# A change to a kernel

A Trainium2 kernel in Tile for eight cores. Each change is traced through the code before it is run; then its result is given, and at the end why.

## The inputs

From the reference program:

~~~python
D_MODEL = 1024
BATCH = 1
SEQ = 256
DEPTH = 1
NORM_EPS = 1e-5
ATT_HEAD_DIM = 128
ATT_HEADS_PER_GROUP = 4
DILATED_GROUPS = ((128, 1), (512, 4), (2048, 16))
N_ATT_GROUPS = len(DILATED_GROUPS)
N_ATT_HEADS = N_ATT_GROUPS * ATT_HEADS_PER_GROUP
ATT_OUT_WIDTH = ATT_HEADS_PER_GROUP * ATT_HEAD_DIM
REL_BUCKETS = 32
REL_MAX_DIST = 2048
RET_HEADS = 4
RET_DK = 128
RET_DV = 256
RET_CHUNK = 128
ROPE_BASE = 10000.0
PROJ_SPLITS = (
    N_ATT_HEADS * ATT_HEAD_DIM, N_ATT_HEADS * ATT_HEAD_DIM, N_ATT_HEADS * ATT_HEAD_DIM,
    RET_HEADS * RET_DK, RET_HEADS * RET_DK,
    RET_HEADS * RET_DV, RET_HEADS * RET_DV,
    D_MODEL, D_MODEL,
)
PROJ_WIDTH = sum(PROJ_SPLITS)
PROJ_OFFSETS = tuple(int(v) for v in np.cumsum(PROJ_SPLITS)[:-1])
N_EXPERTS = 32
TOP_K = 4
D_EXPERT = 1024
SWIGLU_LIMIT = 7.0
SWIGLU_ALPHA = 1.702
MOE_BLOCK = 256
kernel_name = "hybrid_dilated_retention_moe_block"
_drawn_inputs = setup_float32
def setup_float32(seed: int = 0) -> dict:
    key = jax.random.key(0)
    ks = jax.random.split(key, 16)
    D = D_MODEL
    nrm = jax.random.normal
    ret_w = RET_HEADS * RET_DV
    return {
        "x": nrm(ks[0], (BATCH, SEQ, D), jnp.float32),
        "norm_mix_g": 1.0 + 0.02 * nrm(ks[1], (DEPTH, D), jnp.float32),
        "w_in": nrm(ks[2], (DEPTH, D, PROJ_WIDTH), jnp.float32) * D ** -0.5,
        "rel_bias": 0.5 * nrm(ks[3], (REL_BUCKETS, N_ATT_HEADS), jnp.float32),
        "w_att_branch": nrm(ks[4], (DEPTH, ATT_OUT_WIDTH, D), jnp.float32) * ATT_OUT_WIDTH ** -0.5,
        "w_ret_branch": nrm(ks[5], (DEPTH, ret_w, D), jnp.float32) * ret_w ** -0.5,
        "w_out": nrm(ks[6], (DEPTH, D, D), jnp.float32) * D ** -0.5,
        "norm_ffn_g": 1.0 + 0.02 * nrm(ks[7], (DEPTH, D), jnp.float32),
        "w_router": nrm(ks[8], (DEPTH, D, N_EXPERTS), jnp.float32) * D ** -0.5,
        "b_router": 0.01 * nrm(ks[9], (DEPTH, N_EXPERTS), jnp.float32),
        "w1": nrm(ks[10], (DEPTH, N_EXPERTS, D, 2 * D_EXPERT), jnp.float32) * D ** -0.5,
        "b1": 0.01 * nrm(ks[11], (DEPTH, N_EXPERTS, 2 * D_EXPERT), jnp.float32),
        "w2": nrm(ks[12], (DEPTH, N_EXPERTS, D_EXPERT, D), jnp.float32) * D_EXPERT ** -0.5,
        "b2": 0.01 * nrm(ks[13], (DEPTH, N_EXPERTS, D), jnp.float32),
        "norm_final_g": 1.0 + 0.02 * nrm(ks[14], (D,), jnp.float32),
    }
def setup_float32(seed=0):
    import zlib
    import numpy as np
    out = dict(_drawn_inputs(seed))
    spreads = {}
    factors = {'b1': 8.0, 'b2': 8.0, 'norm_final_g': 2.874}
    for name, (base, spread) in spreads.items():
        noise = np.random.default_rng([zlib.crc32(name.encode()), seed]).standard_normal(out[name].shape)
        drawn = base * np.exp(spread * noise) if base else spread * noise
        out[name] = jnp.asarray(drawn.astype(out[name].dtype))
    for name, factor in factors.items():
        out[name] = (out[name] * factor).astype(out[name].dtype)
    return out
def setup_inputs():
    return {k: jnp.asarray(v).astype(jnp.bfloat16) for k, v in setup_float32(0).items()}
~~~

## The kernel

This version passes the check below. Parts that the changes do not touch are left out, as marked.

~~~python
import math
from contextlib import ExitStack
import numpy as np
import concourse.bass as bass
import concourse.tile as tile
from concourse import mybir
F32 = mybir.dt.float32
BF = mybir.dt.bfloat16
ALU = mybir.AluOpType
ACTF = mybir.ActivationFunctionType
AX = mybir.AxisListType
GROUPS = [list(range(8))]
CORES = ("core_a", "core_b", "hbm")
CAP = 64
NA, NB = 6, 3
DEPTH = 3
EPS = 1e-5
def input_shard_spec():
    return {
        "w_out": (None, None, CORES),
        "w_router": (None, CORES, None),
        "w1": (None, CORES, None, None),
        "b1": (None, CORES, None),
        "w2": (None, CORES, None, None),
        "b2": (None, CORES, None),
    }
def _t5_bucket(d):
    d_f = np.maximum(d, 1).astype(np.float32)
    large = 16 + (np.log(d_f / np.float32(16)) / np.float32(math.log(2048 / 16)) * np.float32(16)).astype(np.int32)
    large = np.minimum(large, 31)
    return np.where(d < 16, d, large)
def _constants():
    n = np.arange(384)
    dist = 255 - n
    onehot = np.zeros((32, 384), np.float32)
    b = _t5_bucket(np.maximum(dist, 0))
    onehot[b, n] = 1.0
    mask = np.zeros((3, 384), np.float32)
    for g, (span, dil) in enumerate(((128, 1), (512, 4), (2048, 16))):
        ok = (dist >= 0) & (dist <= span) & (dist % dil == 0)
        mask[g] = np.where(ok, 0.0, -1e30)
    inv = np.float32(10000.0) ** (-np.arange(0, 128, 2, dtype=np.float32) / np.float32(128))
    ang = np.arange(256, dtype=np.float32)[:, None] * inv[None].astype(np.float32)
    rope = np.stack([np.cos(ang), np.sin(ang)], 1).astype(np.float32)
    lg = np.log(1.0 - 2.0 ** (-5.0 - np.arange(4, dtype=np.float32))).astype(np.float32)
    return onehot, mask, rope, lg.reshape(1, 4)
def kernel(tc, ins, outs):
    nc = tc.nc
    out = outs[0]
    onehot_np, mask_np, rope_np, lg_np = _constants()
    c_onehot = nc.inline_tensor(onehot_np, name="c_onehot")
    c_mask = nc.inline_tensor(mask_np, name="c_mask")
    c_rope = nc.inline_tensor(rope_np, name="c_rope")
    c_lg = nc.inline_tensor(lg_np, name="c_lg")
    u_dram = nc.dram_tensor("u_scratch", [3, 384], BF)
    pid = nc.partition_id()
    odd = pid % 2
    j = pid // 2
    x_d = ins["x"]
    w_in = ins["w_in"][0]
    w1, w2 = ins["w1"][0], ins["w2"][0]
    V, S, G, T = nc.vector, nc.scalar, nc.gpsimd, nc.tensor
    SYNC = mybir.DependencyInfo(mybir.DependencyClass.Sync, mybir.DependencyReason.SCHED_ONLY)
    with ExitStack() as outer:
        keep = outer.enter_context(tc.tile_pool(name="keep", bufs=1))
        ring_a = outer.enter_context(tc.tile_pool(name="ring_a", bufs=NA))
        left = ExitStack()
        right = ExitStack()
        p1 = left.enter_context(tc.tile_pool(name="p1", bufs=1))
        pj = right.enter_context(tc.tile_pool(name="pj", bufs=1, side="right"))
        work = right.enter_context(tc.tile_pool(name="work", bufs=1, side="right"))
        xt = p1.tile([128, 2, 1024], BF, name="xt")
        xv = x_d[0].rearrange("(t p) d -> p t d", p=128)
        nc.sync.dma_start(out=xt[:], in_=xv)
        vec = pj.tile([80, 128], BF, name="vec")
        G.dma_start(out=vec[64:72, :], in_=ins["norm_mix_g"][0].rearrange("(k p) -> k p", p=128))
        G.dma_start(out=vec[72:80, :], in_=ins["norm_ffn_g"][0].rearrange("(k p) -> k p", p=128))
        G.dma_start(out=vec[0:64, :], in_=ins["b1"][0].rearrange("e (m p) -> (e m) p", p=128))
        win = pj.tile([128, 8, 1152], BF, name="win")
        V.memset(win[:, :, 768:1152], 0.0)
        wv = w_in.rearrange("(k p) n -> p k n", p=128)
        odd_off = [4608, 5120, 5632, 5760, 6656, 6784]
        for b in range(9):
            a = (b // 3) * 1536 + (b % 3) * 512
            dst = win[:, :, b * 128 : (b + 1) * 128]
            if b < 6:
                step = 128 if b < 2 else 256
                off = a + j * 128 + odd * (odd_off[b] - a) + odd * j * (step - 128)
                nc.sync.dma_start(out=dst, in_=wv[:, :, bass.ds(off, 128)])
            else:
                nc.sync.dma_start(out=dst, in_=wv[:, :, bass.ds(a + j * 128, 128)], cond=(odd == 0))
        wg = pj.tile([128, 8, 256], BF, name="wg")
        for i in range(2):
            nc.sync.dma_start(
                out=wg[:, :, i * 128 : (i + 1) * 128], in_=wv[:, :, bass.ds(7680 + 1024 * i + pid * 128, 128)]
            )
        wb = pj.tile([128, 2, 1024], BF, name="wb")
        G.memset(wb[:], 0.0)
        nc.sync.dma_start(out=wb[:, 0, :], in_=ins["w_att_branch"][0][bass.ds(j * 128, 128), :], cond=(odd == 0))
        nc.sync.dma_start(
            out=wb[:],
            in_=ins["w_ret_branch"][0][bass.ds(j * 256, 256), :].rearrange("(a p) n -> p a n", p=128),
            cond=(odd == 1),
        )
        wout = p1.tile([128, 8, 128], BF, name="wout")
        nc.sync.dma_start(out=wout[:], in_=ins["w_out"][0].rearrange("(k p) n -> p k n", p=128))
        onehot = pj.tile([32, 384], BF, name="onehot")
        G.dma_start(out=onehot[:], in_=c_onehot[:, :])
        rel3 = pj.tile([32, 3], BF, name="rel3")
        rv4 = ins["rel_bias"].rearrange("b (g h) -> b g h", g=3)
        G.dma_start(out=rel3[:].unsqueeze(2), in_=rv4[:, :, bass.ds(j, 1)])
        maskc = pj.tile([3, 384], F32, name="maskc")
        G.dma_start(out=maskc[:], in_=c_mask[:, :])
        rope = pj.tile([128, 2, 2, 64], F32, name="rope")
        G.dma_start(out=rope[:], in_=c_rope[:, :, :].rearrange("(t p) s f -> p t s f", p=128))
        lgt = pj.tile([128, 1], F32, name="lgt")
        G.dma_start(out=lgt[:], in_=c_lg[:, bass.ds(j, 1)].partition_broadcast(128))
        xo = p1.tile([128, 2, 128], BF, name="xo")
        wr = p1.tile([128, 32], BF, name="wr")
        br = p1.tile([128, 32], BF, name="br")
        b2t = keep.tile([4, 1024], BF, name="b2t")
        gfin = keep.tile([128, 128], BF, name="gfin")
        wtiles = []
        wdmas = []
        rings = [ring_a]
        def wdma(out_ap, in_ap):
            d = nc.sync.dma_start(out=out_ap, in_=in_ap)
            if len(wdmas) >= DEPTH:
                tc.add_manual_dep(d.ins, wdmas[-DEPTH].ins.name, SYNC, reason="weight stream depth")
            wdmas.append(d)
        def load_w(n):
            e, r = divmod(n, 3)
            t = rings[-1].tile([128, 8192], BF, name="wt", tag="wt")
            if r < 2:
                v = t[:].rearrange("p (k h n) -> p k h n", k=8, h=2)
                src = w1[e].rearrange("(k p) (h n) -> p k h n", p=128, h=2)
                for kk in range(2):
                    for h in range(2):
                        wdma(
                            v[:, 4 * kk : 4 * kk + 4, h, :],
                            src[:, 4 * kk : 4 * kk + 4, h, r * 512 : (r + 1) * 512],
                        )
            else:
                v = t[:].rearrange("p (k n) -> p k n", k=8)
                src = w2[e].rearrange("(k p) n -> p k n", p=128)
                for kk in range(4):
                    wdma(v[:, 2 * kk : 2 * kk + 2, :], src[:, 2 * kk : 2 * kk + 2, :])
            wtiles.append(v)
        ident = keep.tile([128, 128], BF, name="ident")
        anti = pj.tile([128, 128], BF, name="anti")
        ltri = p1.tile([128, 128], BF, name="ltri")
        ones = keep.tile([128, 128], BF, name="ones")
        V.memset(ones[:], 1.0)
        G.affine_select(ident[:], ones[:], [[-1, 128]], ALU.is_equal, 0.0, base=0, channel_multiplier=1)
        mhalf = keep.tile([128, 2], F32, name="mhalf")
        V.memset(mhalf[:], -0.5)
        lnscale = pj.tile([128, 1], F32, name="lnscale")
        V.memset(lnscale[:], float(-0.5 * math.log(128.0)))
        vpid = nc.vector.partition_id()
        par = pj.tile([128, 8], F32, name="par")
        role = pj.tile([128, 2], F32, name="role")
        G.iota(par[:], [[1, 8]], base=0, channel_multiplier=0, allow_small_or_imprecise_dtypes=True)
        pidf = pj.tile([128, 1], F32, name="pidf")
        V.tensor_copy(pidf[:], par[:, bass.ds(vpid % 2, 1)])
        V.tensor_scalar(role[:, 0:1], pidf[:], -1.0, 1.0, ALU.mult, ALU.add)
        V.tensor_scalar(role[:, 1:2], pidf[:], 0.5, None, ALU.mult)
        def rsqrt_mean(dst, ssq, n):
            V.tensor_scalar(dst, ssq, 1.0 / n, EPS, ALU.mult, ALU.add)
            G.tensor_tensor(dst, dst, mhalf[: dst.shape[0], : dst.shape[1]], ALU.pow)
        def exchange(dst, src, **pattern):
            with tc.collective(replica_groups=GROUPS, shared_outs=[dst[:]], sems=1) as cc:
                inc = cc.remote_dma_broadcast_einops(dst[:], src, remote_sem=cc.sems[0], **pattern)
                cc.wait_inc(cc.sems[0], inc, acquire=[dst[:]])
        gT = keep.tile([4, 2, 128], BF, name="gT")
        PgT = keep.tile([128, 4, 256], BF, name="PgT")
        xg = keep.tile([128, 8, 4 * CAP], BF, name="xg")
        vecT = keep.tile([128, 80], F32, name="vecT")
        x2o = keep.tile([128, 2, 128], F32, name="x2o")
        iota64 = p1.tile([128, CAP], F32, name="iota64")
        with tc.psum_pool(name="ps", bufs=1) as ps:
            ssq = pj.tile([128, 2], F32, name="ssq")
            h = pj.tile([128, 2, 1024], BF, name="h")
            junk = work.tile([128, 1024], BF, name="junk")
            S.activation(junk[:], xt[:, 0, :], ACTF.Square, accum_out=ssq[:, 0:1])
            junkv = work.tile([128, 1024], BF, name="junkv")
            V.scalar_tensor_tensor(
                junkv[:], xt[:, 1, :], 1.0, xt[:, 1, :], ALU.mult, ALU.mult, accum_out=ssq[:, 1:2]
            )
            rs1 = pj.tile([128, 2], F32, name="rs1")
            rsqrt_mean(rs1[:], ssq[:], 1024)
            for t in range(2):
                V.tensor_scalar(h[:, t, :], xt[:, t, :], rs1[:, t : t + 1], None, ALU.mult)
            tpv = ps.tile([128, 80], BF, name="tpv", tag="tp", bufs=2)
            T.transpose(tpv[:], vec[:], ident[:80, :80])
            V.tensor_copy(vecT[:], tpv[:])
            hT = pj.tile([128, 8, 256], BF, name="hT")
            for k in range(8):
                tp = ps.tile([128, 2, 128], BF, name="tp", tag="tp", bufs=2)
                for t in range(2):
                    T.transpose(tp[:, t, :], h[:, t, k * 128 : (k + 1) * 128], ident[:])
                tpf = tp[:].rearrange("p t q -> p (t q)")
                if k % 2 == 0:
                    S.activation(hT[:, k, :], tpf, ACTF.Copy, scale=vecT[:, 64 + k : 65 + k])
                else:
                    V.tensor_scalar(hT[:, k, :], tpf, vecT[:, 64 + k : 65 + k], None, ALU.mult)
            G.affine_select(anti[:], ones[:], [[1, 128]], ALU.is_equal, 0.0, base=-127, channel_multiplier=1)
            ups = ps.tile([3, 384], F32, name="ups", tag="a", bufs=2)
            T.matmul(ups[:], rel3[:], onehot[:], start=True, stop=True)
            ub = pj.tile([3, 384], BF, name="ub")
            V.tensor_tensor(ub[:], ups[:], maskc[:], ALU.add)
            G.dma_start(out=u_dram[:, :], in_=ub[:])
            tz = pj.tile([128, 3, 256], BF, name="tz")
            G.dma_start(out=tz[:], in_=bass.AP(u_dram, 0, [[1, 128], [384, 3], [1, 256]]))
            ij = work.tile([128, 2, 256], F32, name="ij")
            G.iota(ij[:], [[-128, 2], [1, 256]], base=0, channel_multiplier=-1, allow_small_or_imprecise_dtypes=True)
            dec = pj.tile([128, 2, 256], F32, name="dec")
            S.activation(dec[:], ij[:], ACTF.Exp, bias=lnscale[:], scale=lgt[:])
            G.affine_select(dec[:], dec[:], [[-128, 2], [1, 256]], ALU.is_ge, 0.0, base=0, channel_multiplier=-1)
            G.affine_select(ltri[:], ones[:], [[1, 128]], ALU.is_gt, 0.0, base=0, channel_multiplier=-1)
# ... lines 220 to 230 left out
            qk = pj.tile([128, 6, 256], BF, name="qk")
            def att_block(m):
                pp = ps.tile([128, 256], F32, name="pp", tag="a", bufs=2)
                for k in range(8):
                    T.matmul(pp[:], win[:, k, m * 128 : (m + 1) * 128], hT[:, k, :], start=k == 0, stop=k == 7)
                if m % 2 == 0:
                    S.activation(qk[:, m, :], pp[:], ACTF.Copy, scale=128**-0.5 if m < 3 else 1.0)
                else:
                    V.tensor_scalar(qk[:, m, :], pp[:], 128**-0.5 if m < 3 else 1.0, None, ALU.mult)
            rqk = ps.tile([128, 2, 256], F32, name="rqk", tag="b")
# ... lines 241 to 248 left out
            qkr = pj.tile([128, 2, 2, 64, 2], BF, name="qkr")
            cosb, sinb = rope[:, :, 0, :], rope[:, :, 1, :]
            for s in range(2):
                t1, t2 = r5[:, :, s, :, 0], r5[:, :, s, :, 1]
                for o, (c1, c2, op) in enumerate(((cosb, sinb, ALU.subtract), (sinb, cosb, ALU.add))):
                    ta = work.tile([128, 2, 64], F32, name="ta", bufs=2)
                    tb = work.tile([128, 2, 64], F32, name="tb", bufs=2)
# ... lines 256 to 260 left out
            qkT = pj.tile([128, 2, 256], BF, name="qkT")
            for s in range(2):
                tp = ps.tile([128, 2, 128], BF, name="tpr", tag="tp", bufs=2)
# ... lines 264 to 266 left out
            vr = pj.tile([128, 2, 256], BF, name="vr")
            gr = pj.tile([128, 2, 256], F32, name="gr")
            sg = pj.tile([128, 2, 256], F32, name="sg")
            for t in range(2):
                pp = ps.tile([128, 512], F32, name="pvg", tag="a", bufs=2)
# ... lines 272 to 277 left out
            sT = pj.tile([128, 2, 256], BF, name="sT")
            for t in range(2):
                pp = ps.tile([128, 256], F32, name="prs", tag="a", bufs=2)
# ... lines 281 to 284 left out
            pret = ps.tile([128, 2, 256], F32, name="pret", tag="b")
# ... lines 286 to 288 left out
            mv = pj.tile([128, 2, 2], F32, name="mv")
            for t in range(2):
                st = work.tile([128, 6], F32, name="st", bufs=2)
                V.bn_stats(st[:], pret[:, t, :])
                V.bn_aggr(mv[:, t, :], st[:])
            rv = pj.tile([128, 2], F32, name="rv")
# ... lines 295 to 297 left out
            retT = pj.tile([128, 2, 256], BF, name="retT")
            for t in range(2):
                rn = work.tile([128, 256], F32, name="rn", bufs=2)
                V.tensor_scalar(rn[:], pret[:, t, :], mv[:, t, 0:1], rv[:, t : t + 1], ALU.subtract, ALU.mult)
                rb = work.tile([128, 256], BF, name="rb", bufs=2)
                V.tensor_tensor(rb[:], rn[:], sg[:, t, :], ALU.mult)
                tp = ps.tile([128, 2, 128], BF, name="tpo", tag="tp", bufs=2)
# ... lines 305 to 307 left out
            va = pj.tile([128, 2, 384], BF, name="va")
            for t in range(2):
                pp = ps.tile([128, 384], F32, name="pv", tag="a", bufs=2)
# ... lines 311 to 313 left out
            comb = pj.tile([128, 256], BF, name="comb")
            for t in (1, 0):
                nk = 128 * (t + 1)
                sc = ps.tile([128, 3, 256], F32, name="sc", tag="sc")
# ... lines 318 to 329 left out
                mx = work.tile([128, 1], F32, name="mx", bufs=2)
                V.tensor_reduce(mx[:], sc[:, :, :nk], AX.XY, ALU.max, negate=True)
                pe = work.tile([128, 3, 256], F32, name="pe", bufs=2)
                den = work.tile([128, 1], F32, name="den", bufs=2)
                S.activation(pe[:, :, :nk], sc[:, :, :nk], ACTF.Exp, bias=mx[:], accum_out=den[:])
                V.reciprocal(den[:], den[:])
                pn = work.tile([128, 3, 256], BF, name="pn", bufs=2)
                V.tensor_scalar(pn[:, :, :nk], pe[:, :, :nk], den[:], None, ALU.mult)
                po = ps.tile([128, 128], F32, name="po", tag="a", bufs=2)
                n_mm = 3 * (t + 1)
                pTs = []
                for s in range(t + 1):
                    tp = ps.tile([128, 3, 128], BF, name="tpp", tag="tp", bufs=2)
                    for g in range(3):
                        T.transpose(tp[:, g, :], pn[:, g, s * 128 : (s + 1) * 128], ident[:])
                    pT = work.tile([128, 3, 128], BF, name="pT", bufs=3)
# ... lines 346 to 361 left out
                V.scalar_tensor_tensor(
# ... lines 363 to 366 left out
                    ALU.mult,
                    ALU.add,
                )
            sgate = pj.tile([128, 2, 256], F32, name="sgate")
            for i in range(2):
                pp = ps.tile([128, 256], F32, name="pg", tag="a", bufs=2)
                for k in range(8):
                    T.matmul(pp[:], wg[:, k, i * 128 : (i + 1) * 128], hT[:, k, :], start=k == 0, stop=k == 7)
                S.activation(sgate[:, i, :], pp[:], ACTF.Tanh, scale=0.5)
            V.tensor_scalar(sgate[:], sgate[:], 0.5, 0.5, ALU.mult, ALU.add)
            for n in range(NA):
                load_w(n)
            pay1 = pj.tile([128, 8, 256], BF, name="pay1")
            got1 = pj.tile([128, 8, 256], BF, name="got1")
            for m in range(8):
                pp = ps.tile([128, 256], F32, name="pbr", tag="a", bufs=2)
                T.matmul(pp[:], wb[:, 1, m * 128 : (m + 1) * 128], retT[:, 1, :], start=True, stop=False)
                T.matmul(pp[:], wb[:, 0, m * 128 : (m + 1) * 128], comb[:], start=False, stop=True)
                if m % 2 == 0:
                    V.tensor_copy(pay1[:, m, :], pp[:])
                else:
                    S.copy(pay1[:, m, :], pp[:])
            exchange(
                got1, pay1[:].rearrange("p s f -> p (s f)"),
                rearrange="R p (S f) -> S p R f", sizes={"S": 8},
            )
            pa = ps.tile([128, 256], F32, name="pa", tag="a", bufs=2)
            pr = ps.tile([128, 256], F32, name="pr", tag="b")
            for k in range(4):
                T.matmul(pa[:], ident[:], got1[:, 2 * k, :], start=k == 0, stop=k == 3)
            for k in range(4):
                T.matmul(pr[:], ident[:], got1[:, 2 * k + 1, :], start=k == 0, stop=k == 3)
            m1 = work.tile([128, 256], F32, name="m1")
            V.tensor_tensor(m1[:], pa[:], sgate[:, 0, :], ALU.mult)
            m2 = work.tile([128, 256], F32, name="m2")
            V.tensor_tensor(m2[:], pr[:], sgate[:, 1, :], ALU.mult)
            pay2 = pj.tile([128, 256], BF, name="pay2")
            V.tensor_tensor(pay2[:], m1[:], m2[:], ALU.add)
            right.close()
            p3 = left.enter_context(tc.tile_pool(name="p3", bufs=1))
            work = left.enter_context(tc.tile_pool(name="work3", bufs=1))
            hf = p3.tile([128, 2, 1024], BF, name="hf")
            pos = p3.tile([128, 2, 4], F32, name="pos")
            mo = p3.tile([128, 2, 4], F32, name="mo")
            go = p3.tile([128, 2, 4], F32, name="go")
            rings.append(outer.enter_context(tc.tile_pool(name="ring_b", bufs=NB, side="right", reuse_waits="tile")))
            for n in range(NA, NA + NB):
                load_w(n)
            got2 = p3.tile([128, 8, 256], BF, name="got2")
            exchange(got2, pay2[:], repeat="R p f -> S p R f")
            pay3 = p3.tile([128, 194], F32, name="pay3")
            pay3b = pay3[:, 0:128].bitcast(BF)
            p3f = pay3[:, 128:194]
            got3 = p3.tile([128, 8, 194], F32, name="got3")
            got3b = got3[:, :, 0:128].bitcast(BF)
            xoT = work.tile([128, 256], F32, name="xoT")
            tp = ps.tile([128, 2, 128], BF, name="tpx", tag="tp", bufs=2)
            for t in range(2):
                T.transpose(tp[:, t, :], xo[:, t, :], ident[:])
            V.tensor_copy(xoT[:], tp[:].rearrange("p t q -> p (t q)"))
            gfo = work.tile([128, 1], F32, name="gfo")
            V.tensor_copy(gfo[:], vecT[:, bass.ds(vpid + 72, 1)])
            wrf = work.tile([128, 32], F32, name="wrf")
            V.tensor_scalar(wrf[:], wr[:], gfo[:], None, ALU.mult)
            pdT = ps.tile([128, 256], F32, name="pdT", tag="b")
            for k in range(8):
                T.matmul(pdT[:], wout[:, k, :], got2[:, k, :], start=k == 0, stop=k == 7)
            x2T = work.tile([128, 256], F32, name="x2T")
            V.tensor_tensor(x2T[:], pdT[:], xoT[:], ALU.add)
            pd = ps.tile([128, 2, 128], F32, name="pd", tag="a", bufs=2)
            for t in range(2):
# ... lines 438 to 441 left out
            pl = ps.tile([128, 2, 32], F32, name="pl", tag="a", bufs=2)
# ... lines 443 to 447 left out
            for t in range(2):
                junk2 = work.tile([128, 128], F32, name="junk2", bufs=2)
                S.activation(junk2[:], x2o[:, t, :], ACTF.Square, accum_out=p3f[:, 64 + t : 65 + t])
            exchange(got3, pay3[:], repeat="R p f -> S p R f")
            lsum = work.tile([128, 66], F32, name="lsum")
            V.tensor_reduce(lsum[:], got3[:, :, 128:194].rearrange("p r n -> p n r"), AX.X, ALU.add)
            rs2 = p3.tile([128, 2], F32, name="rs2")
            rsqrt_mean(rs2[:], lsum[:, 64:66], 1024)
            x2 = p3.tile([128, 2, 1024], F32, name="x2")
# ... lines 457 to 464 left out
            logit = work.tile([128, 2, 32], F32, name="logit")
            mask = p3.tile([128, 2, 32], F32, name="mask")
            gate = p3.tile([128, 2, 32], F32, name="gate")
            negs = work.tile([128, 2], F32, name="negs")
# ... lines 469 to 473 left out
            for t in range(2):
                m8 = work.tile([128, 8], F32, name="m8", bufs=2)
                V.max(m8[:], logit[:, t, :])
                V.memset(m8[:, 4:8], -3e38)
                rep = work.tile([128, 32], F32, name="rep", bufs=2)
# ... lines 479 to 482 left out
            mob = p3.tile([128, 2, 4], BF, name="mob")
            V.tensor_copy(mob[:], mask[:, :, bass.ds(vpid * 4, 4)])
            ppos = ps.tile([128, 2, 4], F32, name="ppos", tag="b")
# ... lines 486 to 489 left out
            P = p3.tile([128, 2, 4, CAP], BF, name="P")
            def build_p():
                for t in range(2):
                    for e in range(4):
                        V.tensor_scalar(
                            P[:, t, e, :],
                            iota64[:],
                            pos[:, t, e : e + 1],
                            mo[:, t, e : e + 1],
                            ALU.is_equal,
                            ALU.mult,
                        )
            def gather(ps, tag, bufs):
                for k in range(8):
                    pp = ps.tile([128, 256], F32, name="pxg", tag=tag, bufs=bufs)
                    for t in range(2):
                        T.matmul(
                            pp[:],
                            hf[:, t, k * 128 : (k + 1) * 128],
                            P[:, t, :, :].rearrange("p e s -> p (e s)"),
# ... lines 510 to 512 left out
                    if k % 2 == 0:
                        S.activation(xg[:, k, :], pp[:], ACTF.Copy, scale=vecT[:, 72 + k : 73 + k])
                    else:
                        V.tensor_scalar(xg[:, k, :], pp[:], vecT[:, 72 + k : 73 + k], None, ALU.mult)
            def build_pgt(ps, tag, bufs):
                Pg = work.tile([128, 2, 4, 2, CAP], BF, name="Pg")
                for t in range(2):
                    for a in range(2):
                        V.tensor_tensor(
                            Pg[:, t, :, a, :],
                            P[:, t, :, :],
                            go[:, t, :].unsqueeze(2).to_broadcast([128, 4, CAP]),
                            ALU.mult,
                        )
                for e in range(4):
                    tp = ps.tile([128, 2, 128], BF, name="tpg", tag=tag, bufs=bufs)
                    for t in range(2):
                        T.transpose(tp[:, t, :], Pg[:, t, e, :, :].rearrange("p a s -> p (a s)"), ident[:])
                    S.copy(PgT[:, e, :], tp[:].rearrange("p t q -> p (t q)"))
            build_p()
            gather(ps, "a", 2)
            for t in range(2):
                ex = work.tile([128, 32], F32, name="ex", bufs=2)
                S.activation(ex[:], logit[:, t, :], ACTF.Exp, bias=negs[:, t : t + 1])
                gs = work.tile([128, 1], F32, name="gs", bufs=2)
# ... lines 538 to 543 left out
            gob = p3.tile([128, 2, 4], BF, name="gob")
            V.tensor_copy(gob[:], go[:])
            build_pgt(ps, "tp", 2)
            tpg = ps.tile([4, 2, 128], BF, name="tpgT", tag="tp", bufs=2)
            for t in range(2):
                T.transpose(tpg[:, t, :], gob[:, t, :], ident[:])
            V.tensor_copy(gT[:], tpg[:])
        left.close()
        tail = outer.enter_context(tc.tile_pool(name="tail", bufs=1))
        work = outer.enter_context(tc.tile_pool(name="work2", bufs=2))
        part = tail.tile([128, 2, 1024], BF, name="part")
        with tc.psum_pool(name="ps2", bufs=1) as ps:
            acc = [[ps.tile([128, 512], F32, name=f"acc{t}{h}") for h in range(2)] for t in range(2)]
            for t in range(2):
                for hh in range(2):
                    T.matmul(
                        acc[t][hh][:],
                        gT[:, t, :],
                        b2t[:, hh * 512 : (hh + 1) * 512],
                        start=True,
                        stop=False,
                        skip_group_check=True,
                    )
            state = {"n": NA + NB, "ring": 0}
            def load_next():
                if state["n"] < 12:
                    rings.append(rings[0] if state["ring"] < NA else rings[1])
                    state["ring"] = (state["ring"] + 1) % (NA + NB)
                    load_w(state["n"])
                    state["n"] += 1
            def w1_half(ps, wt, e, r, act):
                gu = ps.tile([128, 2, 4, CAP], F32, name="gu", bufs=2)
# ... lines 576 to 585 left out
                gub = work.tile([128, 2, 4, CAP], F32, name="gub")
# ... lines 587 to 594 left out
                gc = work.tile([128, 4, CAP], F32, name="gc")
                V.tensor_scalar(gc[:], gub[:, 0], 7.0, None, ALU.min)
                th = work.tile([128, 4, CAP], F32, name="th")
                S.activation(th[:], gc[:], ACTF.Tanh, scale=0.851)
                uc = work.tile([128, 4, CAP], F32, name="uc")
# ... lines 600 to 602 left out
                V.tensor_tensor(act[:, r * 4 : r * 4 + 4, :], uc[:], th[:], ALU.mult)
            def w2_part(ps, wt, e, act, py):
                for k in range(8):
                    for hh in range(2):
                        T.matmul(
                            py[hh * 64 : hh * 64 + 64, :],
                            act[:, k, :],
                            wt[:, k, hh * 512 : (hh + 1) * 512],
                            start=k == 0,
                            stop=k == 7,
                        )
            def combine(e, yb, acc, start, stop):
                for t in range(2):
                    for hh in range(2):
                        T.matmul(
                            acc[t][hh][:],
                            PgT[hh * 64 : hh * 64 + 64, e, t * 128 : (t + 1) * 128],
                            yb[hh * 64 : hh * 64 + 64, :],
                            start=start,
                            stop=stop,
                            skip_group_check=True,
                        )
            for e in range(4):
                act = work.tile([128, 8, CAP], BF, name="act")
# ... lines 627 to 629 left out
                py = ps.tile([128, 512], F32, name="py")
                w2_part(ps, wtiles[3 * e + 2], e, act, py)
                load_next()
                yb = work.tile([128, 512], BF, name="yb")
                S.copy(yb[:], py[:])
                combine(e, yb, acc, False, e == 3)
            for t in range(2):
                for hh in range(2):
                    dst = part[:, t, hh * 512 : (hh + 1) * 512]
                    if hh == 0:
                        V.tensor_copy(dst, acc[t][hh][:])
                    else:
                        S.copy(dst, acc[t][hh][:])
            redx = tail.tile([128, 8, 2, 128], BF, name="redx")
            exchange(redx, part[:], rearrange="R p t (S d) -> S p R t d", sizes={"S": 8})
            pf = ps.tile([128, 256], F32, name="pf", tag="gu", bufs=2)
            for r in range(8):
                T.matmul(
                    pf[:], ident[:], redx[:, r, :, :].rearrange("p t d -> p (t d)"), start=r == 0, stop=r == 7
                )
            yfin = work.tile([128, 2, 128], F32, name="yfin")
            V.tensor_tensor(yfin[:], pf[:].rearrange("p (t d) -> p t d", t=2), x2o[:], ALU.add)
            pay4 = tail.tile([128, 130], F32, name="pay4")
            p4f = pay4[:, 128:130]
            for t in range(2):
                junk3 = work.tile([128, 128], F32, name="junk3")
                S.activation(junk3[:], yfin[:, t, :], ACTF.Square, accum_out=p4f[:, t : t + 1])
            V.tensor_tensor(
                pay4[:, 0:128].bitcast(BF).rearrange("p (t d) -> p t d", t=2),
                yfin[:],
                gfin[:].unsqueeze(1).to_broadcast([128, 2, 128]),
                ALU.mult,
            )
            got4 = tail.tile([128, 8, 130], F32, name="got4")
            exchange(got4, pay4[:], repeat="R p f -> S p R f")
            sq = work.tile([128, 2], F32, name="sq")
            V.tensor_reduce(sq[:], got4[:, :, 128:130].rearrange("p r n -> p n r"), AX.X, ALU.add)
            rf = work.tile([128, 2], F32, name="rf")
            rsqrt_mean(rf[:], sq[:], 1024)
            yo = tail.tile([128, 2, 1024], BF, name="yo")
# ... lines 670 to 680 left out
~~~

## The check

Each version is built for the chip and then run in the instruction-level simulator with its race detector on. The run must end, and the outputs must be finite and agree with the reference within bounds. A version can fail by a data race, a semaphore race, a deadlock, NaN or inf, wrong values, a read of memory that it has not written, or a refusal by the build. The simulator fills memory that was never written with NaN and refuses most reads of bytes that still belong to an earlier tile. Tile gives a tile its slot at its first write; tiles of one tag take their slots in the order in which the code first writes them, while other ready work may be reordered; a deadlock over slots is found when the kernel is built.

## Change 1, to the kernel above

~~~diff
--- before.py
+++ after.py
@@ -1,5 +1,6 @@
 import math
 from contextlib import ExitStack
+import ml_dtypes
 import numpy as np
 import concourse.bass as bass
 import concourse.tile as tile
@@ -12,7 +13,7 @@
 GROUPS = [list(range(8))]
 CORES = ("core_a", "core_b", "hbm")
 CAP = 64
-NA, NB = 6, 3
+NA, NB = 5, 4
 DEPTH = 3
 EPS = 1e-5
 def input_shard_spec():
@@ -43,13 +44,12 @@
     ang = np.arange(256, dtype=np.float32)[:, None] * inv[None].astype(np.float32)
     rope = np.stack([np.cos(ang), np.sin(ang)], 1).astype(np.float32)
     lg = np.log(1.0 - 2.0 ** (-5.0 - np.arange(4, dtype=np.float32))).astype(np.float32)
-    return onehot, mask, rope, lg.reshape(1, 4)
+    return np.concatenate([onehot, mask]).astype(ml_dtypes.bfloat16), rope, lg.reshape(1, 4)
 def kernel(tc, ins, outs):
     nc = tc.nc
     out = outs[0]
-    onehot_np, mask_np, rope_np, lg_np = _constants()
+    onehot_np, rope_np, lg_np = _constants()
     c_onehot = nc.inline_tensor(onehot_np, name="c_onehot")
-    c_mask = nc.inline_tensor(mask_np, name="c_mask")
     c_rope = nc.inline_tensor(rope_np, name="c_rope")
     c_lg = nc.inline_tensor(lg_np, name="c_lg")
     u_dram = nc.dram_tensor("u_scratch", [3, 384], BF)
@@ -66,16 +66,34 @@
         ring_a = outer.enter_context(tc.tile_pool(name="ring_a", bufs=NA))
         left = ExitStack()
         right = ExitStack()
+        p0 = outer.enter_context(tc.tile_pool(name="p0", bufs=1))
         p1 = left.enter_context(tc.tile_pool(name="p1", bufs=1))
         pj = right.enter_context(tc.tile_pool(name="pj", bufs=1, side="right"))
         work = right.enter_context(tc.tile_pool(name="work", bufs=1, side="right"))
         xt = p1.tile([128, 2, 1024], BF, name="xt")
         xv = x_d[0].rearrange("(t p) d -> p t d", p=128)
         nc.sync.dma_start(out=xt[:], in_=xv)
-        vec = pj.tile([80, 128], BF, name="vec")
-        G.dma_start(out=vec[64:72, :], in_=ins["norm_mix_g"][0].rearrange("(k p) -> k p", p=128))
-        G.dma_start(out=vec[72:80, :], in_=ins["norm_ffn_g"][0].rearrange("(k p) -> k p", p=128))
-        G.dma_start(out=vec[0:64, :], in_=ins["b1"][0].rearrange("e (m p) -> (e m) p", p=128))
+        wdmas = []
+        def chain(d):
+            if len(wdmas) >= DEPTH:
+                tc.add_manual_dep(d.ins, wdmas[-DEPTH].ins.name, SYNC, reason="stream depth")
+            wdmas.append(d)
+        def wdma(out_ap, in_ap, **kw):
+            chain(nc.sync.dma_start(out=out_ap, in_=in_ap, **kw))
+        gB = pj.tile([128, 1024], BF, name="gB")
+        S.dma_start(out=gB[:], in_=ins["norm_mix_g"][0:1, :].partition_broadcast(128))
+        onehot = pj.tile([35, 384], BF, name="onehot")
+        S.dma_start(out=onehot[:], in_=c_onehot[:, :])
+        rel3 = pj.tile([32, 3], BF, name="rel3")
+        rv4 = ins["rel_bias"].rearrange("b (g h) -> b g h", g=3)
+        G.dma_start(out=rel3[:].unsqueeze(2), in_=rv4[:, :, bass.ds(j, 1)])
+        lgt = pj.tile([128, 1], F32, name="lgt")
+        G.dma_start(out=lgt[:], in_=c_lg[:, bass.ds(j, 1)].partition_broadcast(128))
+        vec = pj.tile([72, 128], BF, name="vec")
+        S.dma_start(out=vec[64:72, :], in_=ins["norm_ffn_g"][0].rearrange("(k p) -> k p", p=128))
+        S.dma_start(out=vec[0:64, :], in_=ins["b1"][0].rearrange("e (m p) -> (e m) p", p=128))
+        rope = pj.tile([128, 2, 2, 64], F32, name="rope")
+        S.dma_start(out=rope[:], in_=c_rope[:, :, :].rearrange("(t p) s f -> p t s f", p=128))
         win = pj.tile([128, 8, 1152], BF, name="win")
         V.memset(win[:, :, 768:1152], 0.0)
         wv = w_in.rearrange("(k p) n -> p k n", p=128)
@@ -86,48 +104,31 @@
             if b < 6:
                 step = 128 if b < 2 else 256
                 off = a + j * 128 + odd * (odd_off[b] - a) + odd * j * (step - 128)
-                nc.sync.dma_start(out=dst, in_=wv[:, :, bass.ds(off, 128)])
+                wdma(dst, wv[:, :, bass.ds(off, 128)])
             else:
-                nc.sync.dma_start(out=dst, in_=wv[:, :, bass.ds(a + j * 128, 128)], cond=(odd == 0))
+                wdma(dst, wv[:, :, bass.ds(a + j * 128, 128)], cond=(odd == 0))
         wg = pj.tile([128, 8, 256], BF, name="wg")
         for i in range(2):
-            nc.sync.dma_start(
-                out=wg[:, :, i * 128 : (i + 1) * 128], in_=wv[:, :, bass.ds(7680 + 1024 * i + pid * 128, 128)]
+            wdma(
+                wg[:, :, i * 128 : (i + 1) * 128], wv[:, :, bass.ds(7680 + 1024 * i + pid * 128, 128)]
             )
         wb = pj.tile([128, 2, 1024], BF, name="wb")
         G.memset(wb[:], 0.0)
-        nc.sync.dma_start(out=wb[:, 0, :], in_=ins["w_att_branch"][0][bass.ds(j * 128, 128), :], cond=(odd == 0))
-        nc.sync.dma_start(
-            out=wb[:],
-            in_=ins["w_ret_branch"][0][bass.ds(j * 256, 256), :].rearrange("(a p) n -> p a n", p=128),
+        wdma(wb[:, 0, :], ins["w_att_branch"][0][bass.ds(j * 128, 128), :], cond=(odd == 0))
+        wdma(
+            wb[:],
+            ins["w_ret_branch"][0][bass.ds(j * 256, 256), :].rearrange("(a p) n -> p a n", p=128),
             cond=(odd == 1),
         )
         wout = p1.tile([128, 8, 128], BF, name="wout")
-        nc.sync.dma_start(out=wout[:], in_=ins["w_out"][0].rearrange("(k p) n -> p k n", p=128))
-        onehot = pj.tile([32, 384], BF, name="onehot")
-        G.dma_start(out=onehot[:], in_=c_onehot[:, :])
-        rel3 = pj.tile([32, 3], BF, name="rel3")
-        rv4 = ins["rel_bias"].rearrange("b (g h) -> b g h", g=3)
-        G.dma_start(out=rel3[:].unsqueeze(2), in_=rv4[:, :, bass.ds(j, 1)])
-        maskc = pj.tile([3, 384], F32, name="maskc")
-        G.dma_start(out=maskc[:], in_=c_mask[:, :])
-        rope = pj.tile([128, 2, 2, 64], F32, name="rope")
-        G.dma_start(out=rope[:], in_=c_rope[:, :, :].rearrange("(t p) s f -> p t s f", p=128))
-        lgt = pj.tile([128, 1], F32, name="lgt")
-        G.dma_start(out=lgt[:], in_=c_lg[:, bass.ds(j, 1)].partition_broadcast(128))
+        wdma(wout[:], ins["w_out"][0].rearrange("(k p) n -> p k n", p=128))
         xo = p1.tile([128, 2, 128], BF, name="xo")
         wr = p1.tile([128, 32], BF, name="wr")
         br = p1.tile([128, 32], BF, name="br")
         b2t = keep.tile([4, 1024], BF, name="b2t")
         gfin = keep.tile([128, 128], BF, name="gfin")
         wtiles = []
-        wdmas = []
         rings = [ring_a]
-        def wdma(out_ap, in_ap):
-            d = nc.sync.dma_start(out=out_ap, in_=in_ap)
-            if len(wdmas) >= DEPTH:
-                tc.add_manual_dep(d.ins, wdmas[-DEPTH].ins.name, SYNC, reason="weight stream depth")
-            wdmas.append(d)
         def load_w(n):
             e, r = divmod(n, 3)
             t = rings[-1].tile([128, 8192], BF, name="wt", tag="wt")
@@ -174,24 +175,23 @@
         gT = keep.tile([4, 2, 128], BF, name="gT")
         PgT = keep.tile([128, 4, 256], BF, name="PgT")
         xg = keep.tile([128, 8, 4 * CAP], BF, name="xg")
-        vecT = keep.tile([128, 80], F32, name="vecT")
+        vecT = keep.tile([128, 72], F32, name="vecT")
         x2o = keep.tile([128, 2, 128], F32, name="x2o")
         iota64 = p1.tile([128, CAP], F32, name="iota64")
         with tc.psum_pool(name="ps", bufs=1) as ps:
             ssq = pj.tile([128, 2], F32, name="ssq")
             h = pj.tile([128, 2, 1024], BF, name="h")
+            xgm = pj.tile([128, 2, 1024], F32, name="xgm")
             junk = work.tile([128, 1024], BF, name="junk")
-            S.activation(junk[:], xt[:, 0, :], ACTF.Square, accum_out=ssq[:, 0:1])
-            junkv = work.tile([128, 1024], BF, name="junkv")
-            V.scalar_tensor_tensor(
-                junkv[:], xt[:, 1, :], 1.0, xt[:, 1, :], ALU.mult, ALU.mult, accum_out=ssq[:, 1:2]
-            )
+            for t in range(2):
+                S.activation(junk[:], xt[:, t, :], ACTF.Square, accum_out=ssq[:, t : t + 1])
+                V.tensor_tensor(xgm[:, t, :], xt[:, t, :], gB[:], ALU.mult)
             rs1 = pj.tile([128, 2], F32, name="rs1")
             rsqrt_mean(rs1[:], ssq[:], 1024)
-            for t in range(2):
-                V.tensor_scalar(h[:, t, :], xt[:, t, :], rs1[:, t : t + 1], None, ALU.mult)
-            tpv = ps.tile([128, 80], BF, name="tpv", tag="tp", bufs=2)
-            T.transpose(tpv[:], vec[:], ident[:80, :80])
+            V.tensor_scalar(h[:, 0, :], xgm[:, 0, :], rs1[:, 0:1], None, ALU.mult)
+            S.activation(h[:, 1, :], xgm[:, 1, :], ACTF.Copy, scale=rs1[:, 1:2])
+            tpv = ps.tile([128, 72], BF, name="tpv", tag="tp", bufs=2)
+            T.transpose(tpv[:], vec[:], ident[:72, :72])
             V.tensor_copy(vecT[:], tpv[:])
             hT = pj.tile([128, 8, 256], BF, name="hT")
             for k in range(8):
@@ -200,14 +200,15 @@
                     T.transpose(tp[:, t, :], h[:, t, k * 128 : (k + 1) * 128], ident[:])
                 tpf = tp[:].rearrange("p t q -> p (t q)")
                 if k % 2 == 0:
-                    S.activation(hT[:, k, :], tpf, ACTF.Copy, scale=vecT[:, 64 + k : 65 + k])
+                    S.copy(hT[:, k, :], tpf)
                 else:
-                    V.tensor_scalar(hT[:, k, :], tpf, vecT[:, 64 + k : 65 + k], None, ALU.mult)
+                    V.tensor_copy(hT[:, k, :], tpf)
             G.affine_select(anti[:], ones[:], [[1, 128]], ALU.is_equal, 0.0, base=-127, channel_multiplier=1)
             ups = ps.tile([3, 384], F32, name="ups", tag="a", bufs=2)
-            T.matmul(ups[:], rel3[:], onehot[:], start=True, stop=True)
+            T.matmul(ups[:], rel3[:], onehot[0:32, :], start=True, stop=False)
+            T.matmul(ups[:], ident[32:35, 32:35], onehot[32:35, :], start=False, stop=True)
             ub = pj.tile([3, 384], BF, name="ub")
-            V.tensor_tensor(ub[:], ups[:], maskc[:], ALU.add)
+            V.tensor_copy(ub[:], ups[:])
             G.dma_start(out=u_dram[:, :], in_=ub[:])
             tz = pj.tile([128, 3, 256], BF, name="tz")
             G.dma_start(out=tz[:], in_=bass.AP(u_dram, 0, [[1, 128], [384, 3], [1, 256]]))
@@ -367,17 +368,10 @@
                     ALU.mult,
                     ALU.add,
                 )
-            sgate = pj.tile([128, 2, 256], F32, name="sgate")
-            for i in range(2):
-                pp = ps.tile([128, 256], F32, name="pg", tag="a", bufs=2)
-                for k in range(8):
-                    T.matmul(pp[:], wg[:, k, i * 128 : (i + 1) * 128], hT[:, k, :], start=k == 0, stop=k == 7)
-                S.activation(sgate[:, i, :], pp[:], ACTF.Tanh, scale=0.5)
-            V.tensor_scalar(sgate[:], sgate[:], 0.5, 0.5, ALU.mult, ALU.add)
             for n in range(NA):
                 load_w(n)
-            pay1 = pj.tile([128, 8, 256], BF, name="pay1")
-            got1 = pj.tile([128, 8, 256], BF, name="got1")
+            pay1 = p0.tile([128, 8, 256], BF, name="pay1")
+            got1 = p0.tile([128, 8, 256], BF, name="got1")
             for m in range(8):
                 pp = ps.tile([128, 256], F32, name="pbr", tag="a", bufs=2)
                 T.matmul(pp[:], wb[:, 1, m * 128 : (m + 1) * 128], retT[:, 1, :], start=True, stop=False)
@@ -390,6 +384,13 @@
                 got1, pay1[:].rearrange("p s f -> p (s f)"),
                 rearrange="R p (S f) -> S p R f", sizes={"S": 8},
             )
+            sgate = pj.tile([128, 2, 256], F32, name="sgate")
+            for i in range(2):
+                pp = ps.tile([128, 256], F32, name="pg", tag="a", bufs=2)
+                for k in range(8):
+                    T.matmul(pp[:], wg[:, k, i * 128 : (i + 1) * 128], hT[:, k, :], start=k == 0, stop=k == 7)
+                S.activation(sgate[:, i, :], pp[:], ACTF.Tanh, scale=0.5)
+            V.tensor_scalar(sgate[:], sgate[:], 0.5, 0.5, ALU.mult, ALU.add)
             pa = ps.tile([128, 256], F32, name="pa", tag="a", bufs=2)
             pr = ps.tile([128, 256], F32, name="pr", tag="b")
             for k in range(4):
@@ -400,7 +401,7 @@
             V.tensor_tensor(m1[:], pa[:], sgate[:, 0, :], ALU.mult)
             m2 = work.tile([128, 256], F32, name="m2")
             V.tensor_tensor(m2[:], pr[:], sgate[:, 1, :], ALU.mult)
-            pay2 = pj.tile([128, 256], BF, name="pay2")
+            pay2 = p0.tile([128, 256], BF, name="pay2")
             V.tensor_tensor(pay2[:], m1[:], m2[:], ALU.add)
             right.close()
             p3 = left.enter_context(tc.tile_pool(name="p3", bufs=1))
@@ -412,12 +413,12 @@
             rings.append(outer.enter_context(tc.tile_pool(name="ring_b", bufs=NB, side="right", reuse_waits="tile")))
             for n in range(NA, NA + NB):
                 load_w(n)
-            got2 = p3.tile([128, 8, 256], BF, name="got2")
+            got2 = p0.tile([128, 8, 256], BF, name="got2")
             exchange(got2, pay2[:], repeat="R p f -> S p R f")
-            pay3 = p3.tile([128, 194], F32, name="pay3")
+            pay3 = p0.tile([128, 194], F32, name="pay3")
             pay3b = pay3[:, 0:128].bitcast(BF)
             p3f = pay3[:, 128:194]
-            got3 = p3.tile([128, 8, 194], F32, name="got3")
+            got3 = p0.tile([128, 8, 194], F32, name="got3")
             got3b = got3[:, :, 0:128].bitcast(BF)
             xoT = work.tile([128, 256], F32, name="xoT")
             tp = ps.tile([128, 2, 128], BF, name="tpx", tag="tp", bufs=2)
@@ -425,7 +426,7 @@
                 T.transpose(tp[:, t, :], xo[:, t, :], ident[:])
             V.tensor_copy(xoT[:], tp[:].rearrange("p t q -> p (t q)"))
             gfo = work.tile([128, 1], F32, name="gfo")
-            V.tensor_copy(gfo[:], vecT[:, bass.ds(vpid + 72, 1)])
+            V.tensor_copy(gfo[:], vecT[:, bass.ds(vpid + 64, 1)])
             wrf = work.tile([128, 32], F32, name="wrf")
             V.tensor_scalar(wrf[:], wr[:], gfo[:], None, ALU.mult)
             pdT = ps.tile([128, 256], F32, name="pdT", tag="b")
@@ -511,9 +512,9 @@
                             stop=t == 1,
                         )
                     if k % 2 == 0:
-                        S.activation(xg[:, k, :], pp[:], ACTF.Copy, scale=vecT[:, 72 + k : 73 + k])
+                        S.activation(xg[:, k, :], pp[:], ACTF.Copy, scale=vecT[:, 64 + k : 65 + k])
                     else:
-                        V.tensor_scalar(xg[:, k, :], pp[:], vecT[:, 72 + k : 73 + k], None, ALU.mult)
+                        V.tensor_scalar(xg[:, k, :], pp[:], vecT[:, 64 + k : 65 + k], None, ALU.mult)
             def build_pgt(ps, tag, bufs):
                 Pg = work.tile([128, 2, 4, 2, CAP], BF, name="Pg")
                 for t in range(2):
@@ -551,7 +552,7 @@
         left.close()
         tail = outer.enter_context(tc.tile_pool(name="tail", bufs=1))
         work = outer.enter_context(tc.tile_pool(name="work2", bufs=2))
-        part = tail.tile([128, 2, 1024], BF, name="part")
+        part = pay1[:].rearrange("p (t a) f -> p t (a f)", t=2)
         with tc.psum_pool(name="ps2", bufs=1) as ps:
             acc = [[ps.tile([128, 512], F32, name=f"acc{t}{h}") for h in range(2)] for t in range(2)]
             for t in range(2):
@@ -640,8 +641,8 @@
                         V.tensor_copy(dst, acc[t][hh][:])
                     else:
                         S.copy(dst, acc[t][hh][:])
-            redx = tail.tile([128, 8, 2, 128], BF, name="redx")
-            exchange(redx, part[:], rearrange="R p t (S d) -> S p R t d", sizes={"S": 8})
+            redx = got1[:].rearrange("p r (t d) -> p r t d", t=2)
+            exchange(redx, part, rearrange="R p t (S d) -> S p R t d", sizes={"S": 8})
             pf = ps.tile([128, 256], F32, name="pf", tag="gu", bufs=2)
             for r in range(8):
                 T.matmul(
@@ -649,7 +650,7 @@
                 )
             yfin = work.tile([128, 2, 128], F32, name="yfin")
             V.tensor_tensor(yfin[:], pf[:].rearrange("p (t d) -> p t d", t=2), x2o[:], ALU.add)
-            pay4 = tail.tile([128, 130], F32, name="pay4")
+            pay4 = pay3[:, 0:130]
             p4f = pay4[:, 128:130]
             for t in range(2):
                 junk3 = work.tile([128, 128], F32, name="junk3")
@@ -660,8 +661,8 @@
                 gfin[:].unsqueeze(1).to_broadcast([128, 2, 128]),
                 ALU.mult,
             )
-            got4 = tail.tile([128, 8, 130], F32, name="got4")
-            exchange(got4, pay4[:], repeat="R p f -> S p R f")
+            got4 = got3[:].rearrange("p r f -> p (r f)")[:, 0:1040].rearrange("p (r f) -> p r f", r=8)
+            exchange(got4, pay4, repeat="R p f -> S p R f")
             sq = work.tile([128, 2], F32, name="sq")
             V.tensor_reduce(sq[:], got4[:, :, 128:130].rearrange("p r n -> p n r"), AX.X, ALU.add)
             rf = work.tile([128, 2], F32, name="rf")
~~~

### Trace

1. Hunks in order.
   - NA/NB become 5 and 4. The mask is concatenated under the one-hot as bf16 `[35, 384]`, and `c_mask` goes.
   - New pool `p0`. `wdma`/`chain` move up, and `win`, `wg`, `wb`, `wout` now go through the chain. New `gB`. `onehot`, `vec` and `rope` load from the Activation queue, and `vec` shrinks to 72 rows.
   - `vecT` is 72 wide. `xgm` is new, and `h` comes from `xgm`. `hT` becomes a plain copy.
   - `ups` takes two matmuls, and `ub` is a copy of it.
   - `sgate` moves after exchange 1. `pay1`, `got1`, `pay2`, `got2`, `pay3`, `got3` move to `p0`.
   - vecT indices go from 72 to 64. `part`, `redx`, `pay4`, `got4` become views of `pay1`, `got1`, `pay3`, `got3`.

2. Ring counts. `for n in range(NA): load_w(n)` gives n = 0..4 in ring_a. n = 5..8 go in ring_b through `rings[-1]`, which has 4 slots. `load_next` starts at n = 9 with ring 0, so n = 9, 10, 11 take `rings[0]`, the slots of tiles 0, 1, 2. Tile 9 reuses slot 0, last read by expert 0. The sum 5 + 4 = 9 equals the old 6 + 3, so the wtiles order holds.

3. Does the longer chain make a cycle? Each DMA waits on the one three before it, always earlier in program order on the same issuing queue. There are 9 + 2 + 2 + 1 = 14 before the first weight load, and load 0's first DMA waits on the twelfth. A chained DMA also waits for its destination's memset (`win`, `wb`), which depends on no DMA. The two conditional `wb` writes overlap in bytes but sit in one tile, so Tile orders them. No cycle appears.

4. DMA legality. `S.dma_start` is the hardware path, and the Trainium skill ties casts to the GpSimd queue. `c_onehot` is bf16 into bf16, `rope` f32 into f32, and `gB` and `vec` bf16 into bf16. No cast remains on that queue.

5. Norm path. `junk` is written for t = 0 and then t = 1 on ScalarE, and `ssq` gets both columns. `xgm` is f32 from xt × gB. `h[:, 0]` comes from VectorE and `h[:, 1]` from ScalarE with `scale=rs1[:, 1:2]`. The gain is per column of d, and after transposition that equals the former per-partition scale. Values agree up to rounding.

6. vec indices. Rows 0–63 are b1 and rows 64–71 the ffn gain. `T.transpose(tpv[:], vec[:], ident[:72, :72])` has matching shapes. Readers `vpid + 64` (64..71) and `64 + k` are both updated, and no 72-based index remains in the printed code.

7. Does the mask survive bf16? Values are 0 and about -1e30, finite in bf16. In `ident[32:35, 32:35]` the diagonal is 1 and the off-diagonal zeros give 0 × -1e30 = 0. Row g of `ups` gets mask g. The result was rounded to bf16 in `ub` already.

8. How do the two `ups` matmuls run on the array? `T.matmul(ups[:], rel3[:], onehot[0:32, :], start=True, stop=False)` has K = 32 on partitions 0–31: row group 0. `T.matmul(ups[:], ident[32:35, 32:35], onehot[32:35, :], start=False, stop=True)` has K = 3 starting at partition 32: row group 1. Both operands start at 32, so the placement is legal. Both outputs are `ups[0:3, 0:384]`: 1536 bytes, one bank, quadrant 0.

9. Is the second ordered after the first? They are adjacent on TensorE, and no other engine writes between them. The second's `onehot` rows come with the first's `onehot`, and the earlier transposes already use `ident`, so likely nothing delays it. The Trainium skill (TensorE) says matmuls in different row groups run concurrently, starting about 4 ns apart. Its PSUM page says different row tiles must not access one bank at once, software must synchronise them, and such writes raise a collision at four or more fp32 columns; here there are 384. Tile gives two TensorE instructions queue order only, which is stated not to suffice across row tiles. In-order completion does not separate accesses interleaved cycle by cycle. No printed line closes this.

10. Contrast in `combine`: K = 64 at row 0 goes to `acc[t][0]` and at row 64 to `acc[t][1]`, separate banks. The bias matmul at row 0 into `acc[t][1]` is followed by a row-64 one only after py, the ScalarE copy to `yb` and its wait. Those pairs are separated; the `ups` pair is not.

11. `sgate` after exchange 1. `pg` tiles take tag "a" after the `pbr` tiles and before `pa`, in code order, and are released by the Tanh. `hT` and `wg` live until `right.close()`. Nothing waits in a circle.

12. Views. `part` reads as [128, 2, 1024] over `pay1` (2048 elements), and `redx` [128, 8, 2, 128] fills `got1` exactly. `pay4` is the first 130 columns of `pay3`. `got4` takes 1040 of got3's 1552 elements, all written by the 8 × 130 receive. Readers of `got1` finish before `pay2` and exchange 2, so a peer's later write is two exchanges away. `got3` is read for x2 before the expert phase and before exchange 4. Both are closed by the intervening exchanges and the tracked tiles.

13. Space in phase one, printed tiles only. keep 10,792, ring_a 81,920, p0 19,784, p1 7,296, pj 68,194, work 22,848: 210,834 bytes against about 212,800. Change against the old code: -16,384 + 19,784 - 8,704 + 8,192 + 2,048 - 1,536 - 2,048 - 32 = +1,320. Omitted lines may hold further tiles, so the margin stays undecided. In phase three the printed sum is about 205,700, with room.

14. Weighing. The `ups` pair meets its hazard on every schedule that keeps the two matmuls adjacent, early in the kernel, and Tile puts no wait between them. The space margin is thin but unproved. The forecast is a PSUM bank conflict between the row-0 and row-32 matmuls into `ups`.

Verdict before the run: it fails with a data race (chance of passing: 30 in 100).

### Result

The version failed with a data race.

~~~text
concourse.bass_interp.WorkerRaceCondition: Worker process crashed during simulation: 1 (exit code 1), 2 (exit code 1), 4 (exit code 1), 5 (exit code 1), 6 (exit code 1), 7 (exit code 1), 8 (exit code 1)
Worker 1 raised bass_rust.PsumBankConflict: PSUM bank conflict (core 0): PE WRITE(ups_237) and the earlier PE WRITE(ups_237) both use PSUM bank 2, partitions 0-31, and nothing orders them: the earlier instruction is PE instruction #2 and engine PE is only synchronized with PE instructions through #0. PSUM collision: two Tensor Engine matmuls from different row tiles (stationary operands at SBUF partitions 0 and 32, tiling mode 32x32) write the same PSUM bank quadrant (partitions 0-2 and 0-2) without ordering. The PE array runs different row tiles of one tiling mode concurrently; on trn2 this i [cut]
Prior Instruction I-238 :  PE Matmult wait:S[DMAHW2_88]>=16 out=[dt.float32@ups_237_set:[[384, 3], [1, 384]]] in=[dt.bfloat16@onehot_123_set:[[384, 32], [1, 384]], dt.bfloat16@rel3_125_set:[[3, 32], [1, 3]]] start_tensor_calc=True stop_tensor_calc=False tile_size=(32, 32) tile_position=(0, 0) ldweights=False  update:S[PE_88]++1 layer=timed_kernel
Current Instruction I-239 :  PE Matmult out=[dt.float32@ups_237_set:[[384, 3], [1, 384]]] in=[dt.bfloat16@onehot_123_set+12288:[[384, 3], [1, 384]], dt.bfloat16@ident_159_set+4128:[[128, 3], [1, 3]]] start_tensor_calc=False stop_tensor_calc=True tile_size=(32, 32) tile_position=(32, 0) ldweights=False  update:S[PE_88]++1 layer=timed_kernel
Prior Instruction Traceback:
File "kernel.py", line 208, in kernel
T.matmul(ups[:], rel3[:], onehot[0:32, :], start=True, stop=False)
Current Instruction Traceback:
File "kernel.py",
~~~

## Trying a fix

Steps 8 and 9 found it: I-238 at tile_position (0, 0) and I-239 at (32, 0) both write `ups_237`, bank 2. The message is cut after "this i". A K = 35 matmul needs no second row tile and keeps the bf16 mask rows; `combine` is already safe.

~~~diff
--- before.py
+++ after.py
@@ -85,7 +85,7 @@
         onehot = pj.tile([35, 384], BF, name="onehot")
         S.dma_start(out=onehot[:], in_=c_onehot[:, :])
-        rel3 = pj.tile([32, 3], BF, name="rel3")
+        rel3 = pj.tile([35, 3], BF, name="rel3")
         rv4 = ins["rel_bias"].rearrange("b (g h) -> b g h", g=3)
-        G.dma_start(out=rel3[:].unsqueeze(2), in_=rv4[:, :, bass.ds(j, 1)])
+        G.dma_start(out=rel3[0:32, :].unsqueeze(2), in_=rv4[:, :, bass.ds(j, 1)])
         lgt = pj.tile([128, 1], F32, name="lgt")
         G.dma_start(out=lgt[:], in_=c_lg[:, bass.ds(j, 1)].partition_broadcast(128))
@@ -206,6 +206,6 @@
             G.affine_select(anti[:], ones[:], [[1, 128]], ALU.is_equal, 0.0, base=-127, channel_multiplier=1)
             ups = ps.tile([3, 384], F32, name="ups", tag="a", bufs=2)
-            T.matmul(ups[:], rel3[:], onehot[0:32, :], start=True, stop=False)
-            T.matmul(ups[:], ident[32:35, 32:35], onehot[32:35, :], start=False, stop=True)
+            V.tensor_copy(rel3[32:35, :], ident[32:35, 32:35])
+            T.matmul(ups[:], rel3[:], onehot[:], start=True, stop=True)
             ub = pj.tile([3, 384], BF, name="ub")
             V.tensor_copy(ub[:], ups[:])
~~~

One matmul now writes `ups`, so no pair of row tiles meets there. Rows 32 to 34 of `rel3` hold the 3 by 3 identity, which adds mask row g to output row g. The copy starts at partition 32 on both sides, and the free size of `rel3` stays 6 bytes. The remaining risk is a fault that the early stop hid, perhaps in the reused exchange buffers, though step 12 finds those ordered. Chance of passing: 82 in 100.

The patched version passed the check.

The patched version passed, which bears out the cause; it was not run on a chip. The patch cures the fault: one K = 35 matmul writes `ups`, so no second row tile remains. It keeps the bf16 mask rows and the plain copy into `ub`. It gives up the separate mask matmul and adds a small VectorE copy, for which the matmul waits. No other printed place needs mending, and no run tested the change's other hunks alone.

## Why change 1 failed

The deciding rule comes from the Trainium skill's PSUM page: different row tiles of one tiling mode may not write one bank quadrant unsynchronised. Queue order does not separate them. The old kernel had one matmul there; VectorE added the mask from `maskc`.

A chip would be harmed too: the skill reports error 1004 for such pairs. This kernel on a chip: not run.

The trace in hindsight. The forecast was right. Steps 8 and 9 decided it, with the right rows, bank quadrant and column count.

Step 13 left the space total open because of omitted lines; the first run reached simulation and the patched version passed, so the build's space is settled. The views of step 12 and the chain of step 3 also passed the check in the patched version. The trace named no second fault, and none showed.

To carry over. When an elementwise add is turned into an extra accumulating matmul, check the start partition of every stationary operand in the group: two row tiles of one tiling mode writing one PSUM bank quadrant need a wait or an explicit drain between them, or a change that leaves one row tile, such as one matmul over the joined rows.
